# Folding RMS-norm tail squares and layer-norm partial sums into GpSimd adds, with re-counted waits and an earlier start for the down projection

A Trainium2 kernel in raw Bass, reviewed for correctness before it was run.

## The reference

~~~python
import math
import jax, jax.numpy as jnp
from jax import lax
import numpy as np
D_MODEL = 1024
BATCH = 1
SEQ = 512
DEPTH = 1
MEM_LEN = 256
D_MIX = D_MODEL
CONV_CH = D_MIX // 2
CONV_WIDTH = 31
DA_HEADS = 4
DA_HEAD_DIM = 64
DA_V_DIM = 2 * DA_HEAD_DIM
DA_WIDTH = DA_HEADS * DA_V_DIM
QK_COLS = DA_HEADS * 2 * DA_HEAD_DIM
IN_COLS = 2 * CONV_CH + 2 * QK_COLS + DA_WIDTH
X_HEADS = 4
X_HEAD_DIM = D_MODEL // X_HEADS
D_FF = 2816
ROPE_THETA = 10000.0
Q_BLOCK = 128
NORM_EPS = 1e-6
NEG_INF = -1e30
kernel_name = "hybrid_conformer_diffattn_macaron_block"
def rms_norm(x, g):
    xf = x.astype(jnp.float32)
    y = xf * lax.rsqrt(jnp.mean(xf * xf, axis=-1, keepdims=True) + NORM_EPS)
    return (y * g.astype(jnp.float32)).astype(x.dtype)
def layer_norm(x, g, b):
    xf = x.astype(jnp.float32)
    mu = jnp.mean(xf, axis=-1, keepdims=True)
    xc = xf - mu
    y = xc * lax.rsqrt(jnp.mean(xc * xc, axis=-1, keepdims=True) + NORM_EPS)
    return (y * g.astype(jnp.float32) + b.astype(jnp.float32)).astype(x.dtype)
def swiglu_ffn(x, w_gu, w_down):
    g, u = jnp.split(x @ w_gu, 2, axis=-1)
    return (jax.nn.silu(g) * u) @ w_down
def rope_tables(positions, dim, dtype):
    inv_freq = ROPE_THETA ** (-jnp.arange(0, dim, 2, dtype=jnp.float32) / dim)
    ang = positions.astype(jnp.float32)[..., None] * inv_freq
    return jnp.cos(ang)[:, :, None, :].astype(dtype), jnp.sin(ang)[:, :, None, :].astype(dtype)
def apply_rope(x, cos, sin):
    x1, x2 = jnp.split(x, 2, axis=-1)
    return jnp.concatenate([x1 * cos - x2 * sin, x2 * cos + x1 * sin], axis=-1)
def causal_depthwise_conv(u, w, b):
    k = w.shape[0]
    y = lax.conv_general_dilated(u, w[:, None, :].astype(u.dtype), window_strides=(1,),
                                 padding=[(k - 1, 0)],
                                 dimension_numbers=("NWC", "WIO", "NWC"),
                                 feature_group_count=u.shape[-1])
    return y + b
def differential_attention(q1, q2, k1, k2, v, lam):
    seq = q1.shape[1]
    scale = DA_HEAD_DIM ** -0.5
    outs = []
    for i in range(seq // Q_BLOCK):
        lo, hi = i * Q_BLOCK, (i + 1) * Q_BLOCK
        mask = jnp.arange(lo, hi)[:, None] >= jnp.arange(hi)[None, :]
        s1 = jnp.einsum("bqhd,bkhd->bhqk", q1[:, lo:hi], k1[:, :hi]).astype(jnp.float32) * scale
        s2 = jnp.einsum("bqhd,bkhd->bhqk", q2[:, lo:hi], k2[:, :hi]).astype(jnp.float32) * scale
        p1 = jax.nn.softmax(jnp.where(mask, s1, NEG_INF), axis=-1)
        p2 = jax.nn.softmax(jnp.where(mask, s2, NEG_INF), axis=-1)
        a = (p1 - lam * p2).astype(v.dtype)
        outs.append(jnp.einsum("bhqk,bkhd->bqhd", a, v[:, :hi]))
    return jnp.concatenate(outs, axis=1)
def hybrid_mixer(n, cos, sin, w_in, conv_w, conv_b, conv_ln_g, conv_ln_b,
                 lambda_q1, lambda_k1, lambda_q2, lambda_k2, da_norm_g, w_out, layer_idx):
    bsz, seq, _ = n.shape
    proj = n @ w_in
    conv_in, q, k, v = jnp.split(proj, [2 * CONV_CH, 2 * CONV_CH + QK_COLS,
                                        2 * CONV_CH + 2 * QK_COLS], axis=-1)
    a, g = jnp.split(conv_in, 2, axis=-1)
    u = a * jax.nn.sigmoid(g)
    u = causal_depthwise_conv(u, conv_w, conv_b)
    u = jax.nn.silu(layer_norm(u, conv_ln_g, conv_ln_b))
    q = apply_rope(q.reshape(bsz, seq, 2 * DA_HEADS, DA_HEAD_DIM), cos, sin)
    k = apply_rope(k.reshape(bsz, seq, 2 * DA_HEADS, DA_HEAD_DIM), cos, sin)
    q = q.reshape(bsz, seq, DA_HEADS, 2, DA_HEAD_DIM)
    k = k.reshape(bsz, seq, DA_HEADS, 2, DA_HEAD_DIM)
    v = v.reshape(bsz, seq, DA_HEADS, DA_V_DIM)
    lambda_init = 0.8 - 0.6 * math.exp(-0.3 * layer_idx)
    lam = (jnp.exp(jnp.sum(lambda_q1.astype(jnp.float32) * lambda_k1.astype(jnp.float32)))
           - jnp.exp(jnp.sum(lambda_q2.astype(jnp.float32) * lambda_k2.astype(jnp.float32)))
           + lambda_init)
    o = differential_attention(q[:, :, :, 0], q[:, :, :, 1], k[:, :, :, 0], k[:, :, :, 1], v, lam)
    o = rms_norm(o, da_norm_g) * (1.0 - lambda_init)
    o = o.reshape(bsz, seq, DA_WIDTH)
    return jnp.concatenate([u, o], axis=-1) @ w_out
def memory_cross_attention(h, mem_n, w_xq, w_xkv, w_xo):
    bsz, seq, _ = h.shape
    m = mem_n.shape[1]
    q = (h @ w_xq).reshape(bsz, seq, X_HEADS, X_HEAD_DIM)
    k, v = jnp.split(mem_n @ w_xkv, 2, axis=-1)
    k = k.reshape(bsz, m, X_HEADS, X_HEAD_DIM)
    v = v.reshape(bsz, m, X_HEADS, X_HEAD_DIM)
    s = jnp.einsum("bshd,bmhd->bhsm", q, k).astype(jnp.float32) * (X_HEAD_DIM ** -0.5)
    p = jax.nn.softmax(s, axis=-1).astype(v.dtype)
    o = jnp.einsum("bhsm,bmhd->bshd", p, v).reshape(bsz, seq, D_MODEL)
    return o @ w_xo
def setup_inputs(seed: int = 0) -> dict:
    key = jax.random.key(seed)
    ks = jax.random.split(key, 32)
    f32 = jnp.float32
    def w(k, shape, fan_in):
        return jax.random.normal(k, shape, f32) * (fan_in ** -0.5)
    def gain(k, shape):
        return 1.0 + 0.01 * jax.random.normal(k, shape, f32)
    def small(k, shape, s=0.01):
        return s * jax.random.normal(k, shape, f32)
    L = DEPTH
    x = jax.random.normal(ks[0], (BATCH, SEQ, D_MODEL), f32)
    mem = jax.random.normal(ks[1], (BATCH, MEM_LEN, D_MODEL), f32)
    offsets = jax.random.randint(ks[2], (BATCH, 1), 0, 1024, dtype=jnp.int32)
    positions = (offsets + jnp.arange(SEQ, dtype=jnp.int32)[None, :]).astype(jnp.int32)
    return {
        "x": x,
        "mem": mem,
        "positions": positions,
        "ffn1_norm": gain(ks[3], (L, D_MODEL)),
        "ffn1_w_gu": w(ks[4], (L, D_MODEL, 2 * D_FF), D_MODEL),
        "ffn1_w_down": w(ks[5], (L, D_FF, D_MODEL), D_FF),
        "mix_norm": gain(ks[6], (L, D_MODEL)),
        "w_in": w(ks[7], (L, D_MODEL, IN_COLS), D_MODEL),
        "conv_w": w(ks[8], (L, CONV_WIDTH, CONV_CH), CONV_WIDTH),
        "conv_b": small(ks[9], (L, CONV_CH)),
        "conv_ln_g": gain(ks[10], (L, CONV_CH)),
        "conv_ln_b": small(ks[11], (L, CONV_CH)),
        "lambda_q1": small(ks[12], (L, DA_HEAD_DIM), 0.1),
        "lambda_k1": small(ks[13], (L, DA_HEAD_DIM), 0.1),
        "lambda_q2": small(ks[14], (L, DA_HEAD_DIM), 0.1),
        "lambda_k2": small(ks[15], (L, DA_HEAD_DIM), 0.1),
        "da_norm_g": gain(ks[16], (L, DA_V_DIM)),
        "w_out": w(ks[17], (L, D_MIX, D_MODEL), D_MIX),
        "xattn_norm": gain(ks[18], (L, D_MODEL)),
        "mem_norm": gain(ks[19], (L, D_MODEL)),
        "w_xq": w(ks[20], (L, D_MODEL, D_MODEL), D_MODEL),
        "w_xkv": w(ks[21], (L, D_MODEL, 2 * D_MODEL), D_MODEL),
        "w_xo": w(ks[22], (L, D_MODEL, D_MODEL), D_MODEL),
        "ffn2_norm": gain(ks[23], (L, D_MODEL)),
        "ffn2_w_gu": w(ks[24], (L, D_MODEL, 2 * D_FF), D_MODEL),
        "ffn2_w_down": w(ks[25], (L, D_FF, D_MODEL), D_FF),
        "final_norm": gain(ks[26], (D_MODEL,)),
    }
def reference(x, mem, positions, ffn1_norm, ffn1_w_gu, ffn1_w_down, mix_norm, w_in,
              conv_w, conv_b, conv_ln_g, conv_ln_b, lambda_q1, lambda_k1, lambda_q2, lambda_k2,
              da_norm_g, w_out, xattn_norm, mem_norm, w_xq, w_xkv, w_xo,
              ffn2_norm, ffn2_w_gu, ffn2_w_down, final_norm):
    cos, sin = rope_tables(positions, DA_HEAD_DIM, x.dtype)
    h = x
    for l in range(DEPTH):
        h = h + 0.5 * swiglu_ffn(rms_norm(h, ffn1_norm[l]), ffn1_w_gu[l], ffn1_w_down[l])
        h = h + hybrid_mixer(rms_norm(h, mix_norm[l]), cos, sin, w_in[l], conv_w[l], conv_b[l],
                             conv_ln_g[l], conv_ln_b[l], lambda_q1[l], lambda_k1[l],
                             lambda_q2[l], lambda_k2[l], da_norm_g[l], w_out[l], l)
        h = h + memory_cross_attention(rms_norm(h, xattn_norm[l]), rms_norm(mem, mem_norm[l]),
                                       w_xq[l], w_xkv[l], w_xo[l])
        h = h + 0.5 * swiglu_ffn(rms_norm(h, ffn2_norm[l]), ffn2_w_gu[l], ffn2_w_down[l])
    return rms_norm(h, final_norm)
_drawn_inputs = setup_inputs
def setup_inputs(seed=0):
    import zlib
    import numpy as np
    out = dict(_drawn_inputs(seed))
    spreads = {}
    factors = {'ffn1_norm': 8.0,
     'mix_norm': 6.052,
     'conv_b': 39.782,
     'conv_ln_g': 200.0,
     'conv_ln_b': 200.0,
     'lambda_q2': 116.898,
     'da_norm_g': 200.0,
     'xattn_norm': 30.037,
     'mem_norm': 27.585,
     'ffn2_norm': 199.33,
     'final_norm': 177.047}
    for name, (base, spread) in spreads.items():
        noise = np.random.default_rng([zlib.crc32(name.encode()), seed]).standard_normal(out[name].shape)
        drawn = base * np.exp(spread * noise) if base else spread * noise
        out[name] = __import__('jax').numpy.asarray(drawn.astype(out[name].dtype))
    for name, factor in factors.items():
        out[name] = (out[name] * factor).astype(out[name].dtype)
    return out
~~~

## The kernel before

This version passed the check below.

Parts that the change does not touch are left out, as marked.

~~~python
import math
from contextlib import ExitStack
import numpy as np
import concourse.bass as bass
from concourse import mybir
ALU = mybir.AluOpType
ACT = mybir.ActivationFunctionType
AX = mybir.AxisListType
F32 = mybir.dt.float32
F32R = mybir.dt.float32r
I32 = mybir.dt.int32
P = 128
T = 512
D = 1024
DC = D // P
FF = 2816
FC = FF // P
M = 256
MT = M // P
TT = T // P
CONV = 512
CC = CONV // P
TAPS = 31
PAD = TAPS - 1
HEADS = 4
HD = 64
XH = 4
XC = D // XH // P
EPS = 1e-6
NEG = -1e30
SCALE = HD ** -0.5
XSCALE = (D // XH) ** -0.5
LAMBDA_INIT = 0.8 - 0.6 * math.exp(-0.3 * 0)
Q0, K0, V0 = 2 * CONV, 2 * CONV + 512, 2 * CONV + 1024
N_GU, N_DOWN = FC, 12
GU1, DOWN1 = 0, FC
MIX = DOWN1 + N_DOWN
MIX_ORDER = [("c", 0), ("c", 1), ("q", 0), ("c", 2), ("q", 1), ("c", 3), ("q", 2), ("q", 3)]
VT = MIX + len(MIX_ORDER)
MEM_READ = {3: 0, 5: 1, 7: 2, 8: 3, 12: 5, 16: 7}
V_TOKENS = (2, 3, 0, 1)
MK = VT + 2
MV = MK + 4
WO = MV + 4
XQ = WO + 4
XO = XQ + 4
GU2 = XO + 4
DOWN2 = GU2 + FC
N_TILES = DOWN2 + N_DOWN
POOL_FROM, POOL_TO = MIX + 2, GU2 + 2
GROUPS = [(0, 8), (8, 16), (16, 22)]
G_FFN1, G_MIX, G_XATTN, G_FFN2, G_MEM = 0, 8, 16, 24, 32
C_BIAS, LN_G, LN_B, DA_G = 40, 44, 48, 52
TAP0 = 53
ROPE, LAM = TAP0 + TAPS * CC, TAP0 + TAPS * CC + 2
N_PAR = LAM + 4
TWO_PI = 2.0 * math.pi
# ... lines 58 to 65 left out
def hybrid_layer(nc, x, mem, positions, columns, ffn1_w_gu, ffn1_w_down, w_in, w_out, w_xq, w_xkv, w_xo,
                 ffn2_w_gu, ffn2_w_down, final_gain, out):
    base = (nc.sbuf_base + 63) // 64 * 64
    with ExitStack() as ctx:
        def at(name, offset, shape, dt=F32):
            return nc.alloc_sbuf_tensor_at(name, shape, dt, offset=base + offset)
        def sem(name):
            return ctx.enter_context(nc.semaphore(name))
        KB = 1024
# ... lines 75 to 78 left out
        A, R = 64 * KB, 96 * KB
        S = 192 * KB
# ... lines 81 to 133 left out
        proj = ctx.enter_context(nc.psum_tensor("proj", [P, 4, T], F32))
        score = ctx.enter_context(nc.psum_tensor("score", [P, 2, T], F32))
        turn = ctx.enter_context(nc.psum_tensor("turn", [P, T], F32))
        stat = ctx.enter_context(nc.psum_tensor("stat", [P, T], F32))
# ... lines 138 to 156 left out
                                                       sem("qk_hi_done"), sem("qk_lo_done"))
        v_summed, v_hi_done, v_lo_done = sem("v_summed"), sem("v_hi_done"), sem("v_lo_done")
        mem_sq, mem_std, mem_rd, mem_scaled, mem_turned = (sem("mem_sq"), sem("mem_std"), sem("mem_rd"),
                                                           sem("mem_scaled"), sem("mem_turned"))
        memT_hi_done, memT_lo_done, mkv_hi_done, mkv_lo_done = (sem("memT_hi_done"), sem("memT_lo_done"),
                                                                sem("mkv_hi_done"), sem("mkv_lo_done"))
        scores_done, cmask_set, max_done, exp_done = sem("scores_done"), sem("cmask_set"), sem("max_done"), sem("exp_done")
        sum_rd, ratio_set, attn_done, a_turned = sem("sum_rd"), sem("ratio_set"), sem("attn_done"), sem("a_turned")
        aT_hi_done, aT_lo_done, pv_done = sem("aT_hi_done"), sem("aT_lo_done"), sem("pv_done")
        o_copied, o_sq, o_std, o_rd, o_scaled, o_turned, o_hi_done, o_lo_done = (
            sem("o_copied"), sem("o_sq"), sem("o_std"), sem("o_rd"), sem("o_scaled"), sem("o_turned"),
            sem("o_hi_done"), sem("o_lo_done"))
        ln_mean, ln_centered, ln_sq, ln_acc, ln_var, ln_std, ln_rd, ln_scaled, ln_silu, ln_hi, ln_lo = (
            sem("ln_mean"), sem("ln_centered"), sem("ln_sq"), sem("ln_acc"), sem("ln_var"), sem("ln_std"),
            sem("ln_rd"), sem("ln_scaled"), sem("ln_silu"), sem("ln_hi"), sem("ln_lo"))
        xq_scaled, xq_hi_done, xq_lo_done = sem("xq_scaled"), sem("xq_hi_done"), sem("xq_lo_done")
        xs_done, x_max, x_exp, x_rd, x_norm, x_turn, xp_hi_done, xp_lo_done = (
            sem("xs_done"), sem("x_max"), sem("x_exp"), sem("x_rd"), sem("x_norm"),
            sem("x_turn"), sem("xp_hi_done"), sem("xp_lo_done"))
        xpv_done, xo_hi_done, xo_lo_done = sem("xpv_done"), sem("xo_hi_done"), sem("xo_lo_done")
        table_loaded, y_turned, y_sq, y_gained, y_summed, y_scaled_act, y_scaled_dve, y_last_scaled = (
            sem("table_loaded"), sem("y_turned"), sem("y_sq"), sem("y_gained"), sem("y_summed"),
            sem("y_scaled_act"), sem("y_scaled_dve"), sem("y_last_scaled"))
        gain_landed, y_stored = sem("gain_landed"), sem("y_stored")
        def rows(w):
            return w.rearrange("(k p) c -> p k c", p=P)
# ... lines 183 to 202 left out
        def _(sp):
            def load(b, halves, wait=None):
                if wait is not None:
                    sp.wait_ge(w_lo_done, wait)
                for dst, src in halves:
                    sp.dma_start(dst, src).then_inc(w_landed[b], 16)
            def gu_halves(f, i, b):
                dst = wide(w_raw[b])
# ... lines 211 to 265 left out
        def _(act):
            def split_hi(n, b):
                act.activation(w_hi[b][:, :], w_raw[b][:, :], ACT.Copy).then_inc(w_hi_done, 1)
            def next_hi(n, b):
                act.wait_ge(w_used, n + 1)
                act.wait_ge(w_landed[b], n * 16 + (64 - 16 * b))
                split_hi(n + 2, b)
            def std_of_tokens(phase, d):
                act.wait_ge(stat_done, phase + 1)
                act.activation(r_bc[:, :], stat[:, :], ACT.Sqrt, bias=eps, scale=1.0 / d).then_inc(std_done, 1)
            def tail_squares(done):
                act.wait_ge(hT_ready, done + DC)
                for j in range(2):
                    act.activation(hf[:, j, :], hT[:, DC - 2 + j, :], ACT.Square).then_inc(tail_sq, 1)
            act.dma_start(par[:, :], columns).then_inc(par_landed, 16)
            act.dma_start(pos_i[:, :], positions).then_inc(pos_landed, 16)
# ... lines 282 to 292 left out
            tail_squares(0)
            def gate_up(i, b, f, tile, weights=True):
                n, c = tile + 2 * i + b, FC * f + 2 * i + b
                act.wait_ge(gate_scaled, c + 1)
                act.activation(gate[:, b, :], gate[:, b, :], ACT.Silu).then_inc(silu_done, 1)
                act.wait_ge(hidden_done, c + 1)
                act.activation(h_hi[:, bass.ds(2 * i + b, 1), :], hf[:, b:b + 1, :], ACT.Copy).then_inc(h_hi_done, 1)
                if weights:
                    next_hi(n, b)
            def ffn(f, tile):
# ... lines 303 to 307 left out
                with act.Fori(1, FC // 2) as i:
                    for b in range(2):
                        gate_up(i, b, f, tile)
            def residual_hi(hi, done, gain, chunk):
                act.wait_ge(hT_ready, done + chunk + 1)
                act.activation(hi[:, bass.ds(chunk, 1), :], hT[:, bass.ds(chunk, 1), :], ACT.Copy,
                               scale=par[:, bass.ds(gain + chunk, 1)]).then_inc(xg_hi_done, 1)
            ffn(0, GU1)
            act.wait_ge(lam_sums, 1)
            act.activation(lam_exp, score[:, 1, 0:2], ACT.Exp).then_inc(lam_exped, 1)
            act.wait_ge(hidden_done, FC)
            act.dma_start(mem_rows[:, :, :], mem[0].rearrange("(t p) d -> p t d", p=P)).then_inc(mem_landed, 16)
            with act.Fori(0, 2) as i:
                for q in range(2):
                    for g in range(3):
# ... lines 323 to 325 left out
                        next_hi(DOWN1 + i * 6 + 3 * q + g, (3 * q + g) % 2)
            act.wait_ge(h_lo_done, FC)
            tail_squares(8)
            act.wait_ge(rope_ready, 1)
            act.activation(ang_s[:, :], ang_s[:, :], ACT.Sin).then_inc(trig_done, 1)
            act.activation(ang_c[:, :], ang_c[:, :], ACT.Sin).then_inc(trig_done, 1)
            act.wait_ge(up_scaled, FC)
            std_of_tokens(1, D)
            def column_std():
                act.wait_ge(col_stat, 1)
                act.activation(r_col, turn[:, 0:TT], ACT.Sqrt, bias=eps, scale=1.0 / D).then_inc(col_std, 1)
            def raw_copy(dst, m, j, scale=1.0):
                act.activation(dst, proj[:, 2 * (m % 2) + j, :], ACT.Copy, scale=scale).then_inc(raw_evac, 1)
            def high_qk(h):
# ... lines 340 to 441 left out
            for s in range(17):
# ... lines 443 to 446 left out
                if s == 9:
                    act.wait_ge(ln_var, 1)
                    act.activation(ln_r[:, :], proj[:, 0, :], ACT.Sqrt, bias=eps, scale=1.0 / CONV).then_inc(ln_std, 1)
                if s in (5, 9, 13):
                    o_squares((s - 5) // 4)
# ... lines 452 to 459 left out
                if s == 11:
                    for c in range(CC):
                        act.wait_ge(ln_scaled, c + 1)
                        act.activation(conv[:, c, :], conv[:, c, :], ACT.Silu, bias=par[:, LN_B + c:LN_B + c + 1],
                                       scale=par[:, LN_G + c:LN_G + c + 1]).then_inc(ln_silu, 1)
                if s == 14:
                    for c in range(CC):
                        act.wait_ge(ln_silu, c + 1)
                        act.activation(u_hi[c][:, :], conv[:, c, :], ACT.Copy).then_inc(ln_hi, 1)
                if s % 2 or s == 16:
                    n = MK + (s - 2) // 2
# ... lines 471 to 481 left out
            out_tiles(WO, xb_hi, 16, G_XATTN)
            act.wait_ge(value_r, CC)
            std_of_tokens(2, D)
            def xq_high(h):
                act.wait_ge(xq_scaled, 2 * h + 2)
                act.activation(xq_hi[:, 2 * h:2 * h + 2, :], hf[:, :, :], ACT.Copy).then_inc(xq_hi_done, 1)
            def x_exps(s):
                for j in range(2):
# ... lines 490 to 526 left out
            def y_squares(pair):
                act.wait_ge(y_turned, pair + 1)
                for t in range(TT):
# ... lines 530 to 532 left out
                    act.activation(gate[:, 0, 0:2 * P].rearrange("p (j d) -> p j d", j=2), y_pair(pair, t)[0],
                                   ACT.Square, accum_out=y_ss[:, k:k + 1]).then_inc(y_sq, 1)
            act.wait_ge(hidden_done, 2 * FC)
            act.dma_start(gain_rows[:, :], final_gain).then_inc(gain_landed, 16)
            for pair in range(4):
# ... lines 538 to 552 left out
        def _(pool):
            pool.memset(ones[:, :], 1.0).then_inc(consts_set, 1)
            pool.memset(small[:, 0:1], EPS).then_inc(consts_set, 1)
            pool.memset(ident[:, :], 0.0).then_inc(ident_set, 1)
            pool.wait_ge(ident_set, 1)
            pool.affine_select(out=ident[:, :], in_=ident[:, :], compare_op=ALU.not_equal, fill=1.0, base=0,
                               pattern=[[-1, P]], channel_multiplier=1).then_inc(ident_set, 1)
            def add_square(phase, chunk):
                pool.wait_ge(hT_ready, 8 * phase + chunk + 1)
                src = hT[:, chunk, :]
                if chunk == 0:
                    pool.tensor_tensor(ss[:, :], src, src, ALU.mult).then_inc(ss_done, 1)
                else:
                    pool.wait_ge(ss_done, 6 * phase + chunk)
                    pool.tensor_tensor(sq[:, :], src, src, ALU.mult).then_inc(sq_done, 1)
                    pool.wait_ge(sq_done, 5 * phase + chunk)
                    pool.tensor_tensor(ss[:, :], ss[:, :], sq[:, :], ALU.add).then_inc(ss_done, 1)
            for c in range(DC - 2):
                if c == 4:
                    pool.wait_ge(w_hi_done, 2)
                    pool.wait_ge(w_lo_done, 1)
                    pool.tensor_tensor(w_lo[1][:, :], w_raw[1][:, :], w_hi[1][:, :].bitcast(F32),
                                       ALU.subtract).then_inc(w_lo_done, 1)
                add_square(0, c)
            steps = [0]
            turns, scratch = pr[:, 0, :], pr[:, 1, :]
            def step(ins):
                steps[0] += 1
                ins.then_inc(rope_step, 1)
                pool.wait_ge(rope_step, steps[0])
            def less_turns(dst, src, unit, ahead):
                magic = 1.5 * 2.0 ** 23
                step(pool.tensor_scalar(turns, src, 1.0 / (TWO_PI * unit), ahead, ALU.mult, ALU.add))
                step(pool.tensor_scalar(turns, turns, magic, None, ALU.add))
                step(pool.tensor_scalar(turns, turns, -magic, None, ALU.add))
                for part in pi_parts():
                    step(pool.tensor_scalar(scratch, turns, -part * unit, None, ALU.mult))
                    step(pool.tensor_tensor(dst, src, scratch, ALU.add))
                    src = dst
            pool.wait_ge(ang_ready, 1)
            less_turns(ang_c[:, :], ang_c[:, :], 4096.0, 0.0)
            less_turns(ang_s[:, :], ang_c[:, :], 1.0, 0.0)
            less_turns(ang_c[:, :], ang_c[:, :], 1.0, 0.25)
            step(pool.tensor_scalar(ang_c[:, :], ang_c[:, :], math.pi / 2, None, ALU.add))
            limit = 3.1415925
            step(pool.tensor_scalar(ang_c[:, :], ang_c[:, :], limit, -limit, ALU.min, ALU.max))
            pool.tensor_scalar(ang_s[:, :], ang_s[:, :], limit, -limit, ALU.min, ALU.max).then_inc(rope_ready, 1)
            pool.wait_ge(stat_done, 1)
            for c in range(DC - 2):
                add_square(1, c)
            def next_lo(n, b):
                pool.wait_ge(w_hi_done, n + 3)
                pool.tensor_tensor(w_lo[b][:, :], w_raw[b][:, :], w_hi[b][:, :].bitcast(F32),
                                   ALU.subtract).then_inc(w_lo_done, 1)
            pool.wait_ge(stat_done, 2)
            for b in range(2):
                pool.memset(u_pad[b][:, 0:PAD], 0.0).then_inc(pad_set, 1)
            pool.wait_ge(w_lo_done, POOL_FROM)
            for m, (kind, c) in enumerate(MIX_ORDER):
                b = c % 2
                if m:
                    next_lo(MIX + m, m % 2)
                if kind == "c":
# ... lines 616 to 621 left out
                    if c >= 2:
                        pool.wait_ge(conv_done, c - 1)
                    pool.tensor_tensor(u_pad[b][:, PAD:PAD + T], c_raw[:, b, 1, :], c_raw[:, b, 0, :],
                                       ALU.mult).then_inc(u_done, 1)
                    if m == 0:
                        next_lo(MIX, 0)
                else:
# ... lines 629 to 633 left out
                    for j in range(2):
                        pool.wait_ge(q_sin, 2 * c + j + 1)
                        pool.wait_ge(q_cos, 2 * c + j + 1)
                        pool.tensor_tensor(q_raw[:, b, j, :], q_raw[:, b, j, :], q_swap[:, b, j, :],
                                           ALU.add).then_inc(q_rot, 1)
            pool.wait_ge(q_sin, 2 * HEADS)
            pool.memset(cmask[:, :], 0.0).then_inc(cmask_set, 1)
            pool.wait_ge(cmask_set, 1)
            pool.affine_select(out=cmask[:, T - P:], in_=cmask[:, T - P:], compare_op=ALU.is_ge, fill=NEG, base=0,
                               pattern=[[-1, P]], channel_multiplier=1).then_inc(cmask_set, 1)
            next_lo(VT, 0)
            next_lo(VT + 1, 1)
            for s in range(3, 17, 2):
                if s == 9:
                    pool.wait_ge(ln_rd, 1)
                    for c in range(CC):
                        pool.tensor_tensor(conv[:, c, :], conv[:, c, :], ln_r[:, :], ALU.mult).then_inc(ln_scaled, 1)
                n = MK + (s - 2) // 2
                next_lo(n, n % 2)
                if s == 5:
                    for c in range(CC):
                        pool.wait_ge(ln_centered, c + 1)
                        if c == 0:
                            pool.tensor_tensor(ss[:, :], conv[:, 0, :], conv[:, 0, :], ALU.mult).then_inc(ln_acc, 1)
                        else:
                            pool.wait_ge(ln_acc, c)
                            pool.tensor_tensor(sq[:, :], conv[:, c, :], conv[:, c, :], ALU.mult).then_inc(ln_sq, 1)
                            pool.wait_ge(ln_sq, c)
                            pool.tensor_tensor(ss[:, :], ss[:, :], sq[:, :], ALU.add).then_inc(ln_acc, 1)
            next_lo(MK + 7, 1)
            def out_tiles(first, phase):
                for t in range(4):
                    if first + t != WO:
                        pool.wait_ge(w_lo_done, first + t + 2)
                        next_lo(first + t, t % 2)
                    for c in (2 * t, 2 * t + 1):
                        if c < DC - 2:
                            add_square(phase, c)
            out_tiles(WO, 2)
            for h in range(4):
                next_lo(XQ + h, h % 2)
            pool.wait_ge(stat_done, 3)
            out_tiles(XO, 3)
        @block.vector
        def _(dve):
# ... lines 679 to 681 left out
            def next_lo(n, b):
                dve.wait_ge(w_hi_done, n + 3)
                split_lo(b)
            def r_of_tokens(phase):
                dve.wait_ge(std_done, phase + 1)
                dve.reciprocal(r_bc[:, :], r_bc[:, :]).then_inc(r_done, 1)
            def low_of_gained(lo, hi, done, gain, chunk):
                dve.wait_ge(xg_hi_done, done + chunk + 1)
                dve.scalar_tensor_tensor(out=lo[:, bass.ds(chunk, 1), :], in0=hT[:, bass.ds(chunk, 1), :],
                                         scalar=par[:, bass.ds(gain + chunk, 1)],
# ... lines 692 to 707 left out
            dve.wait_ge(pos_bc, 1)
            dve.tensor_scalar(ang_c[:, :], score[:, 0, :], inv_freq, None, ALU.mult).then_inc(ang_ready, 1)
            dve.wait_ge(w_lo_done, 2)
            def gate_up(i, b, f, tile, weights=True):
                n, c = tile + 2 * i + b, FC * f + 2 * i + b
                dve.wait_ge(gate_sum, c + 1)
                dve.tensor_tensor(gate[:, b, :], proj[:, 2 * b, :], r_bc[:, :], ALU.mult).then_inc(gate_scaled, 1)
                dve.wait_ge(w_used, n + 1)
                dve.tensor_tensor(up[:, b, :], proj[:, 2 * b + 1, :], r_bc[:, :], ALU.mult).then_inc(up_scaled, 1)
                dve.wait_ge(silu_done, c + 1)
                dve.wait_ge(up_scaled, c + 1)
                dve.tensor_tensor(hf[:, b, :], gate[:, b, :], up[:, b, :], ALU.mult).then_inc(hidden_done, 1)
                dve.wait_ge(h_hi_done, c + 1)
                dve.tensor_tensor(h_lo[:, bass.ds(2 * i + b, 1), :], hf[:, b:b + 1, :],
# ... lines 722 to 724 left out
            def ffn(f, tile):
# ... lines 726 to 731 left out
                with dve.Fori(1, FC // 2) as i:
                    for b in range(2):
                        gate_up(i, b, f, tile)
            def residual(q, j, chunk, factor):
                dve.scalar_tensor_tensor(out=hT[:, bass.ds(chunk, 1), :], in0=proj[:, 2 * q + j:2 * q + j + 1, :],
                                         scalar=factor, in1=hT[:, bass.ds(chunk, 1), :],
                                         op0=ALU.mult, op1=ALU.add).then_inc(hT_ready, 1)
            ffn(0, GU1)
            dve.wait_ge(lam_exped, 1)
# ... lines 741 to 751 left out
            dve.scalar_tensor_tensor(out=neg_lam, in0=lam_exp[:, 1:2], scalar=-LAMBDA_INIT, in1=lam_exp[:, 0:1],
                                     op0=ALU.add, op1=ALU.subtract).then_inc(lam_set, 1)
            dve.tensor_scalar(da_gain, par[:, DA_G:DA_G + 1], 1.0 - LAMBDA_INIT, None, ALU.mult).then_inc(lam_set, 1)
            r_of_tokens(1)
            dve.wait_ge(r_done, 2)
# ... lines 757 to 761 left out
            def convolve(c, first, end, between={}):
                u, y = u_pad[c % 2], conv[:, c, :]
                for j in range(first, end):
                    if j == 0:
                        dve.wait_ge(u_done, c + 1)
                        dve.tensor_scalar(y, u[:, 0:T], cw[:, c:c + 1], par[:, C_BIAS + c:C_BIAS + c + 1], ALU.mult,
                                          ALU.add).then_inc(conv_step, 1)
                    else:
                        dve.wait_ge(conv_step, (TAPS - 1) * c + j)
                        dve.scalar_tensor_tensor(out=y, in0=u[:, j:j + T], scalar=cw[:, CC * j + c:CC * j + c + 1],
                                                 in1=y, op0=ALU.mult, op1=ALU.add).then_inc(
                                                     conv_done if j == TAPS - 1 else conv_step, 1)
                    if (c, j) in between:
# ... lines 775 to 790 left out
            V_TAPS = 14
# ... lines 792 to 819 left out
            def combine(s):
# ... lines 821 to 827 left out
                dve.scalar_tensor_tensor(out=probs(s, 0)[:, 0:w], in0=probs(s, 1)[:, 0:w], scalar=ratio[:, s % 2:s % 2 + 1],
                                         in1=probs(s, 0)[:, 0:w], op0=ALU.mult, op1=ALU.add).then_inc(attn_done, 1)
            def aT_low(s):
                w = (s % 4 + 1) * P
# ... lines 832 to 846 left out
            def o_outputs(h):
# ... lines 848 to 850 left out
                for i in range(TT):
                    k = 2 * ((4 * h + i) % 8)
                    dve.tensor_scalar(o_rows[:, i * P:(i + 1) * P], stat[:, i * P:(i + 1) * P], inverse[:, k:k + 1],
                                      None, ALU.mult).then_inc(o_copied, 1)
            def o_norm(h):
                dve.wait_ge(o_std, h + 1)
                dve.reciprocal(o_r, o_ss).then_inc(o_rd, 1)
                dve.wait_ge(o_rd, h + 1)
                for i in range(TT):
                    dve.tensor_scalar(o_rows[:, i * P:(i + 1) * P], o_rows[:, i * P:(i + 1) * P], o_r[:, i:i + 1],
                                      None, ALU.mult).then_inc(o_scaled, 1)
            def o_low(h):
                dve.wait_ge(o_hi_done, h + 1)
# ... lines 864 to 873 left out
            for s in range(17):
# ... lines 875 to 892 left out
                if s == 6:
                    dve.wait_ge(ln_mean, 1)
                    for c in range(CC):
                        dve.scalar_tensor_tensor(out=conv[:, c, :], in0=proj[:, 1, :], scalar=-1.0 / CONV,
                                                 in1=conv[:, c, :], op0=ALU.mult, op1=ALU.add).then_inc(ln_centered, 1)
                if s == 9:
                    dve.wait_ge(ln_std, 1)
                    dve.reciprocal(ln_r[:, :], ln_r[:, :]).then_inc(ln_rd, 1)
                if s == 15:
                    for c in range(CC):
                        dve.wait_ge(ln_hi, c + 1)
                        dve.tensor_tensor(u_lo[:, c, :], conv[:, c, :], u_hi[c][:, :].bitcast(F32),
                                          ALU.subtract).then_inc(ln_lo, 1)
                if s in (6, 10, 14):
                    o_norm((s - 6) // 4)
# ... lines 908 to 933 left out
            def x_maxima(s):
                k = 2 * (s % 2)
                dve.wait_ge(xs_done, s + 1)
                dve.tensor_reduce(neg_max[:, k:k + 2], score[:, s % 2, :].rearrange("p (j m) -> p j m", j=2), AX.X,
                                  ALU.max, negate=True).then_inc(x_max, 1)
            def x_normed(s):
                k = 2 * (s % 2)
# ... lines 941 to 943 left out
                for j in range(2):
                    p = pr[:, s % 2, j * M:(j + 1) * M]
                    dve.tensor_scalar(p, p, inverse[:, k + j:k + j + 1], None, ALU.mult).then_inc(x_norm, 1)
            def xp_low(s):
                bank, h, q0 = (turn, stat)[s % 2], s // 2, (s % 2) * M
# ... lines 949 to 991 left out
            dve.wait_ge(y_sq, 4 * TT)
            dve.tensor_reduce(y_total, y_ss.rearrange("p (t k) -> p t k", t=TT), AX.X, ALU.add).then_inc(y_summed, 1)
            dve.wait_ge(col_std, 2)
            dve.reciprocal(r_col, r_col).then_inc(col_r, 1)
            dve.wait_ge(col_r, 2)
            dve.wait_ge(y_gained, 3 * TT)
            for t in range(TT):
                if t % 2 == 0:
                    row = y_rows[:, t, 0:(DC - 2) * P]
                    dve.tensor_scalar(row, row, r_col[:, t:t + 1], None, ALU.mult).then_inc(y_scaled_dve, 1)
                turned, gain, rows = y_pair(3, t)
                dve.scalar_tensor_tensor(out=rows, in0=turned, scalar=r_col[:, t:t + 1], in1=gain, op0=ALU.mult,
                                         op1=ALU.mult).then_inc(y_last_scaled, 1)
        @block.tensor
        def _(pe):
            def product(dst, w, x, first, last):
                pe.matmul(dst, w[0], x[0], start=first, stop=False)
                pe.matmul(dst, w[0], x[1], start=False, stop=False)
                return pe.matmul(dst, w[1], x[0], start=False, stop=last)
            def cols(b, k, j, n=8):
                return [wide(w[b], n)[:, k, j * P:(j + 1) * P] for w in (w_hi, w_lo)]
            def token_stats(phase):
                pe.wait_ge(ss_done, 6 * (phase + 1))
                pe.wait_ge(tail_sq, 2 * (phase + 1))
                pe.matmul(stat[:, :], ones[:, :], ss[:, :], start=True, stop=False)
                pe.matmul(stat[:, :], ones[:, :], hf[:, 0, :], start=False, stop=False)
                pe.matmul(stat[:, :], ones[:, :], hf[:, 1, :], start=False, stop=True).then_inc(stat_done, 1)
            def column_stats(dst, phase):
                pe.wait_ge(ss_done, 6 * (phase + 1))
                pe.wait_ge(tail_sq, 2 * (phase + 1))
                for t in range(TT):
                    for n, part in enumerate((ss[:, :], hf[:, 0, :], hf[:, 1, :])):
                        last = pe.matmul(dst[:, t:t + 1], part[:, t * P:(t + 1) * P], ones[:, 0:1], start=(n == 0),
                                         stop=(n == 2))
                last.then_inc(col_stat, 1)
            pe.wait_ge(consts_set, 2)
            pe.wait_ge(ident_set, 2)
            for c in range(DC):
                pe.wait_ge(x_landed[c // 4], 16)
                if c >= 6:
                    pe.wait_ge(hT_ready, c - 3)
                for t in range(TT):
                    last = pe.transpose(x_bank(c)[:, t * P:(t + 1) * P], x_rows[:, t, c * P:(c + 1) * P], ident[:, :])
                last.then_inc(x_turned, 1)
            def gate_up(i, b, f, tile, between=None):
                n, c = tile + 2 * i + b, FC * f + 2 * i + b
                pe.wait_ge(w_lo_done, n + 1)
                if between is None:
                    pe.wait_ge(gate_scaled, c - 1)
                    pe.wait_ge(up_scaled, c - 1)
                for j in range(2):
                    for k in range(DC):
# ... lines 1044 to 1055 left out
                        pe.wait_ge(xg_lo_done, first + k + 1)
                    last = product(proj[:, j, :], cols(0, k, j), (xa_hi[:, k, :], xa_lo[:, k, :]), k == 0, k == DC - 1)
                    if k == DC - 1:
                        last.then_inc(w_used if j else gate_sum, 1)
                        if j == 0 and after_gate is not None:
                            after_gate()
            def down_group(f, first, down, i, q, g):
                f0, f1 = GROUPS[g]
                b = (3 * q + g) % 2
                pe.wait_ge(w_lo_done, down + i * 6 + 3 * q + g + 1)
                pe.wait_ge(h_lo_done, FC * f + f1)
                if g == 0:
                    pe.wait_ge(up_scaled, FC * (f + 1))
                    pe.wait_ge(hT_ready, first + 8 + i * 4 + 2 * q - 2)
                for j in range(2):
                    for k in range(f0, f1):
                        last = product(proj[:, 2 * q + j, :], cols(b, k - f0, j, f1 - f0),
                                       (h_hi[:, k, :], h_lo[:, k, :]), k == 0, k == FC - 1)
                last.then_inc(w_used, 1)
            def gates_and_ups(f, tile):
                with pe.Fori(1, FC // 2) as i:
                    for b in range(2):
                        gate_up(i, b, f, tile)
            pe.wait_ge(hT_ready, 2)
            first_tile(0, GU1, 0, None)
            pe.wait_ge(pos_ready, 1)
            pe.matmul(score[:, 0, :], ones[0:1, :], pos_f[:, :], start=True, stop=True).then_inc(pos_bc, 1)
            pe.wait_ge(lam_prod, 2)
            pe.matmul(score[:, 1, 0:2], ones[0:HD, :], lam_pr[:, :], start=True, stop=True).then_inc(lam_sums, 1)
            pe.wait_ge(hT_ready, DC)
            gate_up(0, 1, 0, GU1, lambda: token_stats(0))
# ... lines 1087 to 1091 left out
            def turn_memory(first):
# ... lines 1093 to 1098 left out
                for c in range(first, first + 4):
# ... lines 1100 to 1103 left out
                    if c % 2:
                        last.then_inc(mem_turned, 1)
            def column_pair(n, m, x, ready=None, between=None):
                pe.wait_ge(w_lo_done, n + 1)
                for j in range(2):
                    for k in range(DC):
                        if ready is not None and j == 0:
                            ready(k)
                        last = product(proj[:, 2 * (m % 2) + j, :], cols(n % 2, k, j), x(k), k == 0, k == DC - 1)
                    if j == 0 and between is not None:
                        between()
                last.then_inc(w_used, 1)
            for m in range(len(MIX_ORDER)):
                if m < 2:
                    pe.wait_ge(hT_ready, 16 if m else 14)
                else:
                    pe.wait_ge(raw_evac, 2 * (m - 1))
                column_pair(MIX + m, m, lambda k: (xa_hi[:, k, :], xa_lo[:, k, :]),
                            (lambda k: pe.wait_ge(xg_lo_done, 8 + k + 1)) if m == 0 else None,
                            (lambda: token_stats(1)) if m == 0 else None)
                if m == 0:
                    column_stats(turn, 1)
                if m == 6:
                    turn_memory(0)
            pe.wait_ge(raw_evac, 2 * len(MIX_ORDER))
            for half in range(2):
                pe.wait_ge(w_lo_done, VT + half + 1)
                for t in V_TOKENS:
                    for k in range(4):
                        kk = 4 * half + k
                        w = [broad(w_[half])[:, k, :] for w_ in (w_hi, w_lo)]
                        xt = [x_[:, kk, t * P:(t + 1) * P] for x_ in (xa_hi, xa_lo)]
# ... lines 1136 to 1139 left out
            def scores(s):
# ... lines 1141 to 1149 left out
                for a in range(2):
                    half = slice(a * HD, (a + 1) * HD)
                    q = [t[half, h, 0, i * P:(i + 1) * P] for t in (qk_hi, qk_lo)]
                    k = [t[half, h, 1, 0:w] for t in (qk_hi, qk_lo)]
                    product(score_bank(s)[:, a, 0:w], q, k, True, True).then_inc(scores_done, 1)
            def turn_probs(s):
                i = s % 4
# ... lines 1157 to 1184 left out
            def mem_tile(t):
# ... lines 1186 to 1191 left out
                if t == 3:
                    pe.wait_ge(ln_centered, CC)
                if t == 4:
                    pe.wait_ge(mkv_lo_done, 4)
                    pe.wait_ge(ln_std, 1)
                if t == 6:
                    pe.wait_ge(mkv_lo_done, 5)
# ... lines 1199 to 1214 left out
            for s in range(17):
                if s < 16:
                    turn_probs(s)
                if s + 2 < 16:
                    scores(s + 2)
                if s >= 1:
                    attend(s - 1)
                if s >= 7 and s % 4 == 3:
                    turn_outputs((s - 7) // 4)
                if s % 2 and s < 16:
                    mem_tile(s // 2)
                if s == 6:
                    pe.wait_ge(mkv_lo_done, 2)
                    pe.wait_ge(conv_done, CC)
                    for c in range(CC):
                        last = pe.matmul(proj[:, 1, :], ones[:, :], conv[:, c, :], start=(c == 0), stop=(c == CC - 1))
                    last.then_inc(ln_mean, 1)
                if s == 8:
                    pe.wait_ge(mkv_lo_done, 3)
                    pe.wait_ge(ln_acc, CC)
                    pe.matmul(proj[:, 0, :], ones[:, :], ss[:, :], start=True, stop=True).then_inc(ln_var, 1)
            def mixed(k):
                return (u_hi[k][:, :], u_lo[:, k, :]) if k < CC else (xa_hi[:, k, :], xa_lo[:, k, :])
            def mixed_part(t, j, part):
                b = t % 2
                for k in (4, 5, 6, 0, 1, 2, 3) if part == 0 else (7,):
                    if t == 0 and j == 0 and part == 0:
                        if k >= 4:
                            pe.wait_ge(o_lo_done, k - 3)
                        else:
                            pe.wait_ge(ln_lo, k + 1)
                    last = product(proj[:, 2 * (1 - b) + j, :], cols(b, k, j), mixed(k), k == 4, k == DC - 1)
                return last
# ... lines 1248 to 1341 left out
            x_attend(2)
            def crossed_part(t, j, part):
                b = t % 2
                for k in range(0, 6) if part == 0 else range(6, DC):
# ... lines 1346 to 1396 left out
def kernel(**inputs):
# ... lines 1398 to 1401 left out
    for name in ("x", "mem", "positions", "columns", "ffn1_w_gu", "ffn1_w_down", "w_in", "w_out", "w_xq", "w_xkv",
# ... lines 1403 to 1405 left out
        elif name == "final_norm":
            a = np.tile(np.asarray(inputs[name]), (P, 1))
# ... lines 1408 to 1410 left out
        args.append(nc.dram_tensor(f"in_{name}", a.shape, mybir.dt.from_np(a.dtype), kind="ExternalInput").ap())
    args.append(nc.dram_tensor("out_y", (1, T, D), F32, kind="ExternalOutput").ap())
# ... lines 1413 to 1416 left out
~~~

## The change

The change takes fp32 statistics matmuls off TensorE. GpSimd adds the last two squared chunks in `hf` into `ss`, so a token or column statistic needs one ones-matmul per output instead of three. It also sums the first three convolution channels into `sq`, so the layer-norm mean needs two matmuls instead of four. Phase 1 keeps a three-matmul form so that its statistic is not delayed, and the first down group starts as soon as its own two PSUM banks are free.

~~~diff
--- before.py
+++ after.py
@@ -165,10 +165,10 @@
         aT_hi_done, aT_lo_done, pv_done = sem("aT_hi_done"), sem("aT_lo_done"), sem("pv_done")
         o_copied, o_sq, o_std, o_rd, o_scaled, o_turned, o_hi_done, o_lo_done = (
             sem("o_copied"), sem("o_sq"), sem("o_std"), sem("o_rd"), sem("o_scaled"), sem("o_turned"),
             sem("o_hi_done"), sem("o_lo_done"))
-        ln_mean, ln_centered, ln_sq, ln_acc, ln_var, ln_std, ln_rd, ln_scaled, ln_silu, ln_hi, ln_lo = (
-            sem("ln_mean"), sem("ln_centered"), sem("ln_sq"), sem("ln_acc"), sem("ln_var"), sem("ln_std"),
+        ln_partial, ln_mean, ln_centered, ln_sq, ln_acc, ln_var, ln_std, ln_rd, ln_scaled, ln_silu, ln_hi, ln_lo = (
+            sem("ln_partial"), sem("ln_mean"), sem("ln_centered"), sem("ln_sq"), sem("ln_acc"), sem("ln_var"), sem("ln_std"),
             sem("ln_rd"), sem("ln_scaled"), sem("ln_silu"), sem("ln_hi"), sem("ln_lo"))
         xq_scaled, xq_hi_done, xq_lo_done = sem("xq_scaled"), sem("xq_hi_done"), sem("xq_lo_done")
         xs_done, x_max, x_exp, x_rd, x_norm, x_turn, xp_hi_done, xp_lo_done = (
             sem("xs_done"), sem("x_max"), sem("x_exp"), sem("x_rd"), sem("x_norm"),
@@ -562,19 +562,25 @@
                 src = hT[:, chunk, :]
                 if chunk == 0:
                     pool.tensor_tensor(ss[:, :], src, src, ALU.mult).then_inc(ss_done, 1)
                 else:
-                    pool.wait_ge(ss_done, 6 * phase + chunk)
                     pool.tensor_tensor(sq[:, :], src, src, ALU.mult).then_inc(sq_done, 1)
+                    pool.wait_ge(ss_done, 8 * phase + chunk)
                     pool.wait_ge(sq_done, 5 * phase + chunk)
                     pool.tensor_tensor(ss[:, :], ss[:, :], sq[:, :], ALU.add).then_inc(ss_done, 1)
+            def add_tail(phase):
+                pool.wait_ge(tail_sq, 2 * phase + 2)
+                for j in range(2):
+                    pool.wait_ge(ss_done, 8 * phase + 6 + j)
+                    pool.tensor_tensor(ss[:, :], ss[:, :], hf[:, j, :], ALU.add).then_inc(ss_done, 1)
             for c in range(DC - 2):
                 if c == 4:
                     pool.wait_ge(w_hi_done, 2)
                     pool.wait_ge(w_lo_done, 1)
                     pool.tensor_tensor(w_lo[1][:, :], w_raw[1][:, :], w_hi[1][:, :].bitcast(F32),
                                        ALU.subtract).then_inc(w_lo_done, 1)
                 add_square(0, c)
+            add_tail(0)
             steps = [0]
             turns, scratch = pr[:, 0, :], pr[:, 1, :]
             def step(ins):
                 steps[0] += 1
@@ -599,8 +605,10 @@
             pool.tensor_scalar(ang_s[:, :], ang_s[:, :], limit, -limit, ALU.min, ALU.max).then_inc(rope_ready, 1)
             pool.wait_ge(stat_done, 1)
             for c in range(DC - 2):
                 add_square(1, c)
+            pool.wait_ge(stat_done, 2)
+            add_tail(1)
             def next_lo(n, b):
                 pool.wait_ge(w_hi_done, n + 3)
                 pool.tensor_tensor(w_lo[b][:, :], w_raw[b][:, :], w_hi[b][:, :].bitcast(F32),
                                    ALU.subtract).then_inc(w_lo_done, 1)
@@ -642,8 +650,12 @@
             pool.affine_select(out=cmask[:, T - P:], in_=cmask[:, T - P:], compare_op=ALU.is_ge, fill=NEG, base=0,
                                pattern=[[-1, P]], channel_multiplier=1).then_inc(cmask_set, 1)
             next_lo(VT, 0)
             next_lo(VT + 1, 1)
+            pool.wait_ge(conv_done, CC - 1)
+            pool.tensor_tensor(sq[:, :], conv[:, 0, :], conv[:, 1, :], ALU.add).then_inc(ln_partial, 1)
+            pool.wait_ge(ln_partial, 1)
+            pool.tensor_tensor(sq[:, :], sq[:, :], conv[:, 2, :], ALU.add).then_inc(ln_partial, 1)
             for s in range(3, 17, 2):
                 if s == 9:
                     pool.wait_ge(ln_rd, 1)
                     for c in range(CC):
@@ -662,8 +674,10 @@
                             pool.tensor_tensor(ss[:, :], ss[:, :], sq[:, :], ALU.add).then_inc(ln_acc, 1)
             next_lo(MK + 7, 1)
             def out_tiles(first, phase):
                 for t in range(4):
+                    if t == 3:
+                        add_tail(phase)
                     if first + t != WO:
                         pool.wait_ge(w_lo_done, first + t + 2)
                         next_lo(first + t, t % 2)
                     for c in (2 * t, 2 * t + 1):
@@ -1010,20 +1024,20 @@
                 return pe.matmul(dst, w[1], x[0], start=False, stop=last)
             def cols(b, k, j, n=8):
                 return [wide(w[b], n)[:, k, j * P:(j + 1) * P] for w in (w_hi, w_lo)]
             def token_stats(phase):
-                pe.wait_ge(ss_done, 6 * (phase + 1))
-                pe.wait_ge(tail_sq, 2 * (phase + 1))
+                pe.wait_ge(ss_done, 8 * phase + 8)
+                pe.matmul(stat[:, :], ones[:, :], ss[:, :], start=True, stop=True).then_inc(stat_done, 1)
+            def token_stats_early(phase):
+                pe.wait_ge(ss_done, 8 * phase + 6)
+                pe.wait_ge(tail_sq, 2 * phase + 2)
                 pe.matmul(stat[:, :], ones[:, :], ss[:, :], start=True, stop=False)
                 pe.matmul(stat[:, :], ones[:, :], hf[:, 0, :], start=False, stop=False)
                 pe.matmul(stat[:, :], ones[:, :], hf[:, 1, :], start=False, stop=True).then_inc(stat_done, 1)
             def column_stats(dst, phase):
-                pe.wait_ge(ss_done, 6 * (phase + 1))
-                pe.wait_ge(tail_sq, 2 * (phase + 1))
+                pe.wait_ge(ss_done, 8 * phase + 8)
                 for t in range(TT):
-                    for n, part in enumerate((ss[:, :], hf[:, 0, :], hf[:, 1, :])):
-                        last = pe.matmul(dst[:, t:t + 1], part[:, t * P:(t + 1) * P], ones[:, 0:1], start=(n == 0),
-                                         stop=(n == 2))
+                    last = pe.matmul(dst[:, t:t + 1], ss[:, t * P:(t + 1) * P], ones[:, 0:1], start=True, stop=True)
                 last.then_inc(col_stat, 1)
             pe.wait_ge(consts_set, 2)
             pe.wait_ge(ident_set, 2)
             for c in range(DC):
@@ -1064,9 +1078,9 @@
                 b = (3 * q + g) % 2
                 pe.wait_ge(w_lo_done, down + i * 6 + 3 * q + g + 1)
                 pe.wait_ge(h_lo_done, FC * f + f1)
                 if g == 0:
-                    pe.wait_ge(up_scaled, FC * (f + 1))
+                    pe.wait_ge(up_scaled, FC * (f + 1) - 1 + q)
                     pe.wait_ge(hT_ready, first + 8 + i * 4 + 2 * q - 2)
                 for j in range(2):
                     for k in range(f0, f1):
                         last = product(proj[:, 2 * q + j, :], cols(b, k - f0, j, f1 - f0),
@@ -1119,9 +1133,9 @@
                 else:
                     pe.wait_ge(raw_evac, 2 * (m - 1))
                 column_pair(MIX + m, m, lambda k: (xa_hi[:, k, :], xa_lo[:, k, :]),
                             (lambda k: pe.wait_ge(xg_lo_done, 8 + k + 1)) if m == 0 else None,
-                            (lambda: token_stats(1)) if m == 0 else None)
+                            (lambda: token_stats_early(1)) if m == 0 else None)
                 if m == 0:
                     column_stats(turn, 1)
                 if m == 6:
                     turn_memory(0)
@@ -1224,11 +1238,12 @@
                 if s % 2 and s < 16:
                     mem_tile(s // 2)
                 if s == 6:
                     pe.wait_ge(mkv_lo_done, 2)
+                    pe.wait_ge(ln_partial, 2)
+                    pe.matmul(proj[:, 1, :], ones[:, :], sq[:, :], start=True, stop=False)
                     pe.wait_ge(conv_done, CC)
-                    for c in range(CC):
-                        last = pe.matmul(proj[:, 1, :], ones[:, :], conv[:, c, :], start=(c == 0), stop=(c == CC - 1))
+                    last = pe.matmul(proj[:, 1, :], ones[:, :], conv[:, CC - 1, :], start=False, stop=True)
                     last.then_inc(ln_mean, 1)
                 if s == 8:
                     pe.wait_ge(mkv_lo_done, 3)
                     pe.wait_ge(ln_acc, CC)
~~~

## The check

The check is the build for the chip, then a run in the instruction-level simulator with its race detector on. The run must end, and the outputs must be finite and agree with the reference within bounds. The ways it can end:

A. it passes
B. a data race: two accesses to the same memory (SBUF, PSUM or DRAM) that nothing orders, a PSUM bank conflict among them
C. a semaphore race: a wait that different increments can meet, or an increment or clear that is not ordered with a wait and can change what the wait sees
D. deadlock or hang: instructions wait on each other for ever, whether the build finds the cycle, the simulator stops, or the run times out
E. NaN or inf turns up in an output or on the way
F. wrong values: finite, but they differ from the reference by more than the check allows
G. a read of memory that was never written or still holds another tile's data, or an access out of bounds
H. the build refuses the kernel: no space, an operand or instruction that the hardware rules do not allow, or a check of the builder such as low-precision accumulation
I. the chip stops the program with an error

## The review, before the run

**`ss_done` counts.** Each phase now adds 6 + 2 = 8.
- `add_square` waits `8 * phase + chunk`, and chunk 0 brings the count to 8p+1.
- `add_tail` waits 8p+6 and then 8p+7.
- `token_stats` and `column_stats` wait 8p+8, and `token_stats_early(1)` waits 14.
- `sq_done` stays at five per phase. Only Pool increments either semaphore, so no wait is ambiguous.

**`ss` in phase 1.** PE reads the six-chunk `ss` and both `hf` halves, then raises `stat_done` to 2. Pool waits `stat_done, 2` before `add_tail(1)` rewrites `ss`. `column_stats(turn, 1)` then waits for 16. The tail is neither lost nor counted twice.

**`hf`.** Pool now reads it after `tail_sq`. Later overwrites by ACT or DVE sit behind a PE statistic that waited for the full `ss_done`, for example `stat_done` → std → `r_done` → gate → silu → `hf`. In phase 1 Pool finishes before `column_stats`, which was the last `hf` reader before. Safe.

**`sq` in `add_square`.** The multiply now precedes the `ss_done` wait. Chunk 2 therefore overwrites `sq` right behind chunk 1's `ss + sq`, with no semaphore between them. This is a write after read on one engine, on identical partitions. The Trainium skill's "GPSIMD Engine Reference" says a core starts the next instruction after finishing its own share of the last, and places the danger in reading another core's partitions. The order is physically sound. The RAW on `sq` and the RAW on `ss` keep their waits. The remaining doubt is whether the race detector accepts a same-engine WAR. This place deserves the least trust.

**Early down group.** For q=0 the wait is `FC*(f+1) - 1`, the up evacuation of c=20. That trip has b=0 and uses banks 0 and 1, exactly the banks q=0 writes. For q=1 the wait is FC*(f+1), covering c=21 in banks 2 and 3. The gate read of bank 0 is covered because DVE issued it before the up read. VectorE is strict FIFO ("PSUM — Partial Sum Buffer" in the Trainium skill). The old kernel already leaned on same-engine order: `h_lo` reads `hf[b]` and DVE rewrites it two trips later without waiting on `h_lo_done`.

**Layer-norm mean.** Pool waits `conv_done, CC - 1`. The `conv_step` thresholds force channels into order, so 3 means channels 0 to 2. `ln_partial` orders the two adds and then PE. DVE's centering overwrites `conv` only after `ln_mean`. Pool's next write of `sq` follows `ln_centered`. The group on `proj[:, 1, :]` is start/stop correct, and it opens after `mkv_lo_done, 2`.

**Deadlock, Pool before the s loop.** `next_lo(n)` builds tile n+2, so MK and MK+1 are built before the new wait. PE can run through s=4 and first needs MK+2 in `mem_tile(2)` at s=5. DVE must finish channel 3 before its s=6 wait on `ln_mean`, so channel 2 ends well earlier. The exact placement is not shown, but a cycle looks unlikely.

**Deadlock, `out_tiles`.** `add_tail` at t=3 delays only `next_lo(first+3)`, which builds tile first+5. The tail needs all eight residual chunks, which use tiles up to first+3. Those low parts come from `next_lo(first+1)` or earlier. ACT's `next_hi` does not wait on that low part either.

**Handover to DVE.** The low part of GU2+1 now arrives later. `POOL_TO` is defined as the matching handover count, so DVE presumably waits for it as Pool waits for `POOL_FROM`.

**PSUM and numerics.** Repeated `start=True` in separate columns of `turn` clears flags and not data, as before. Reassociating fp32 sums is harmless. `sq` is live earlier than before; an aliased buffer in the unseen layout is a small risk.

A 0.73, B 0.14, C 0.02, D 0.06, E 0.01, F 0.02, G 0.01, H 0.01, I 0.00

Forecast: A

## The result

The version failed with a data race.

~~~text
RaceCondition: Single-core race (core 0)
WRITE(sq_91) without proper synchronization with prior op READ(sq_91) which is Pool instruction #12, but this WRITE is only synchronized with Pool instructions through #11.
Prior Instruction I-1404 :  PL TensorTensor wait:S[sq_done]>=1 out=[dt.float32@ss_90_set:[[512, 128], [1, 512]]] in=[dt.float32@ss_90_set:[[512, 128], [1, 512]], dt.float32@sq_91_set:[[512, 128], [1, 512]]] op=AluOpType.add  update:S[ss_done]++1
Current Instruction I-1406 :  PL TensorTensor wait:S[hT_ready]>=3 out=[dt.float32@sq_91_set:[[512, 128], [1, 512]]] in=[dt.float32@hT_49_set+1024:[[4096, 128], [1, 512]], dt.float32@hT_49_set+1024:[[4096, 128], [1, 512]]] op=AluOpType.mult  update:S[sq_done]++1
~~~

## The repair

A later version passed the same check. Against the failing version:

~~~diff
--- before.py
+++ after.py
@@ -557,20 +557,20 @@
             pool.wait_ge(ident_set, 1)
             pool.affine_select(out=ident[:, :], in_=ident[:, :], compare_op=ALU.not_equal, fill=1.0, base=0,
                                pattern=[[-1, P]], channel_multiplier=1).then_inc(ident_set, 1)
             def add_square(phase, chunk):
                 pool.wait_ge(hT_ready, 8 * phase + chunk + 1)
                 src = hT[:, chunk, :]
                 if chunk == 0:
                     pool.tensor_tensor(ss[:, :], src, src, ALU.mult).then_inc(ss_done, 1)
                 else:
+                    pool.wait_ge(ss_done, 8 * phase + chunk)
                     pool.tensor_tensor(sq[:, :], src, src, ALU.mult).then_inc(sq_done, 1)
-                    pool.wait_ge(ss_done, 8 * phase + chunk)
                     pool.wait_ge(sq_done, 5 * phase + chunk)
                     pool.tensor_tensor(ss[:, :], ss[:, :], sq[:, :], ALU.add).then_inc(ss_done, 1)
             def add_tail(phase):
                 pool.wait_ge(tail_sq, 2 * phase + 2)
                 for j in range(2):
                     pool.wait_ge(ss_done, 8 * phase + 6 + j)
                     pool.tensor_tensor(ss[:, :], ss[:, :], hf[:, j, :], ALU.add).then_inc(ss_done, 1)
             for c in range(DC - 2):
                 if c == 4:
~~~

## Why

**The fault.** The change moved one wait in Pool's `add_square`. Before, a chunk after the first waited, after its `hT_ready` wait, at `pool.wait_ge(ss_done, 6 * phase + chunk)` and only then wrote `sq`. The failing version writes `sq` first and waits afterwards:

`pool.tensor_tensor(sq[:, :], src, src, ALU.mult).then_inc(sq_done, 1)`
`pool.wait_ge(ss_done, 8 * phase + chunk)`

That wait did two jobs. It ordered the read of `ss` after the last write of `ss`. It also ordered the overwrite of the only `sq` buffer after the previous add had read it. In its new place it still does the first job and no longer does the second.

**The events, phase 0.**
- Chunk 0 writes `ss` and raises `ss_done` to 1.
- Chunk 1 writes `sq` and raises `sq_done` to 1. Its add waits `ss_done` ≥ 1 and `sq_done` ≥ 1, reads `sq`, and raises `ss_done` to 2.
- Chunk 2 waits `hT_ready` ≥ 3 and overwrites `sq`.

The message names this pair. I-1404 waits `S[sq_done]>=1`, which is `5 * phase + chunk` for chunk 1. I-1406 waits `S[hT_ready]>=3`, which is `8 * phase + chunk + 1` for chunk 2, and it reads `hT` at offset 1024, which is 2 × 512.

When chunk 2's multiply is issued, the latest `add_square` result that Pool has waited for is chunk 1's multiply, through `sq_done` ≥ 1. The add comes after it in Pool's stream. The add's completion shows only in `ss_done` = 2, and the wait for 2 now stands behind the overwrite. This fits "only synchronized with Pool instructions through #11" with the add as #12. `hT_ready` speaks of `hT`, not of the add.

As far as the printed code shows, chunks 2 to 5 of every phase have this gap; the tool's message names the first.

**The repair.** One line moves back: `pool.wait_ge(ss_done, 8 * phase + chunk)` stands again before the multiply. Chunk 2 then waits for `ss_done` ≥ 2, which only chunk 1's add can bring about, so the read of `sq` has ended before the write starts. The add still gets its order on `ss`, because the wait comes earlier in the same instruction stream. This is a real semaphore edge between the two accesses, so it cures the unordered pair. The price is that a chunk's multiply can no longer start beside the previous chunk's add.

**What has no part in it.** The base 8 in place of 6 is needed, because `add_tail` adds two increments per phase; the repair keeps it. It also keeps `add_tail`, `token_stats_early`, the one-matmul statistics, `ln_partial`, and the down group's `FC * (f + 1) - 1 + q`. The repaired version passed with all of them, so the check found no second fault there.

**Not settled.** How the tool numbers Pool instructions is not shown, so which instruction is #11 cannot be counted with certainty. Giving `sq` a second buffer would be another way to let the multiply run early; not run.

## On a chip

Harm on a chip looks unlikely, though no chip run is shown. The Trainium skill's "GPSIMD Engine Reference" says that each core serves its own 16 partitions and starts the next instruction only after finishing its share of the last, and here the read and the overwrite cover the same partitions. That page does not state a guarantee for this exact case, so whether the checker is stricter than the hardware here is not settled.

## The review in hindsight

The review found the exact pair, chunk 2's multiply over `sq` behind chunk 1's `ss + sq`, and called it the place of least trust, yet gave B only 0.14. The sentence "The order is physically sound." may well be right of the chip. The fault was to let it weigh so much in a forecast of the check, while it left "whether the race detector accepts a same-engine WAR" open.

The precedent for same-engine order that it gives under the early down group, `hf[b]` rewritten by DVE "without waiting on `h_lo_done`", was not shown to rest on bare program order. On that path PE waits `w_lo_done`, and `gate_sum` and `silu_done` follow before the rewrite, so a semaphore chain may exist.

The code held better precedents on Pool itself. The layer-norm loop has the same multiply-into-`sq`, add-into-`ss` shape and puts `pool.wait_ge(ln_acc, c)` before the multiply. `step` waits after every instruction of the rope arithmetic but the last, so overwrites of `scratch` are covered. The kernel that passed had its `ss_done` wait before the multiply too. All three point to B.

The verdicts on the `ss_done` counts, `ln_partial`, the early down group and the deadlock paths agree with the repaired version passing.

## What to carry to other kernels

When a change moves a wait past an instruction, list every hazard that the wait closed, including the overwrite of a scratch buffer whose last reader signals on that same semaphore. Under this race detector, program order on GpSimd did not order a write after an earlier read of the same tile; a wait that covers the reader's own completion did. When the same reuse pattern appears elsewhere in the kernel with a wait in front, treat its absence as a failure to expect unless another semaphore chain or an explicit drain orders the pair, even where the chip would probably keep the order.
